# A change to a kernel

A Trainium2 kernel in raw Bass. Each change is traced through the code before it is run; then its result is given, and at the end why.

## The inputs

From the reference program:

~~~python
D_MODEL = 2048
BATCH = 1
SEQ = 512
DEPTH = 1
GLA_HEADS = 4
GLA_KEY_WIDTH = D_MODEL // 2
GLA_VAL_WIDTH = D_MODEL
GLA_DK = GLA_KEY_WIDTH // GLA_HEADS
GLA_DV = GLA_VAL_WIDTH // GLA_HEADS
GLA_GATE_RANK = 16
GLA_GATE_NORMALIZER = 16.0
GLA_CHUNK = 64
CONV_CHANNELS = D_MODEL
CONV_KERNEL = 31
PEER_HEADS = 8
PEER_N_KEYS = 128
PEER_N_EXPERTS = PEER_N_KEYS * PEER_N_KEYS
PEER_DKEY = 256
PEER_HALF = PEER_DKEY // 2
PEER_TOPK = 16
PEER_TOKEN_BLOCK = 128
EPS = 1e-6
IN_SIZES = (GLA_KEY_WIDTH, GLA_KEY_WIDTH, GLA_VAL_WIDTH, GLA_VAL_WIDTH,
            GLA_GATE_RANK, GLA_GATE_RANK, 2 * CONV_CHANNELS, D_MODEL, D_MODEL)
IN_WIDTH = 2 * GLA_KEY_WIDTH + 2 * GLA_VAL_WIDTH + 2 * GLA_GATE_RANK + 2 * CONV_CHANNELS + 2 * D_MODEL
kernel_name = "hybrid_gla_conformer_peer_encoder"
_drawn_inputs = setup_inputs
def setup_inputs(seed: int = 0) -> dict:
    key = jax.random.key(seed)
    ks = jax.random.split(key, 24)
    L, D = DEPTH, D_MODEL
    def nrm(k, shape, scale):
        return jax.random.normal(k, shape, jnp.float32) * scale
    return {
        "x": nrm(ks[0], (BATCH, SEQ, D), 1.0),
        "norm1_g": 1.0 + nrm(ks[1], (L, D), 0.02),
        "w_in": nrm(ks[2], (L, D, IN_WIDTH), D ** -0.5),
        "gla_gk_fwd_w": nrm(ks[3], (L, GLA_GATE_RANK, GLA_KEY_WIDTH), GLA_GATE_RANK ** -0.5),
        "gla_gk_fwd_b": nrm(ks[4], (L, GLA_KEY_WIDTH), 0.1),
        "gla_gk_bwd_w": nrm(ks[5], (L, GLA_GATE_RANK, GLA_KEY_WIDTH), GLA_GATE_RANK ** -0.5),
        "gla_gk_bwd_b": nrm(ks[6], (L, GLA_KEY_WIDTH), 0.1),
        "gla_onorm_g": 1.0 + nrm(ks[7], (L, GLA_HEADS, GLA_DV), 0.02),
        "gla_w_o": nrm(ks[8], (L, GLA_VAL_WIDTH, D), GLA_VAL_WIDTH ** -0.5),
        "conv_w": nrm(ks[9], (L, CONV_KERNEL, CONV_CHANNELS), CONV_KERNEL ** -0.5),
        "conv_b": nrm(ks[10], (L, CONV_CHANNELS), 0.01),
        "conv_ln_g": 1.0 + nrm(ks[11], (L, CONV_CHANNELS), 0.02),
        "conv_ln_b": nrm(ks[12], (L, CONV_CHANNELS), 0.01),
        "conv_w_pw2": nrm(ks[13], (L, CONV_CHANNELS, D), CONV_CHANNELS ** -0.5),
        "w_out": nrm(ks[14], (L, D, D), D ** -0.5),
        "norm2_g": 1.0 + nrm(ks[15], (L, D), 0.02),
        "peer_w_q": nrm(ks[16], (L, D, PEER_HEADS * PEER_DKEY), D ** -0.5),
        "peer_keys": nrm(ks[17], (L, PEER_HEADS, 2, PEER_N_KEYS, PEER_HALF), PEER_HALF ** -0.5),
        "peer_u": nrm(ks[18], (L, PEER_N_EXPERTS, D), D ** -0.5),
        "peer_v": nrm(ks[19], (L, PEER_N_EXPERTS, D), PEER_HEADS ** -0.5),
        "final_norm_g": 1.0 + nrm(ks[20], (D,), 0.02),
    }
def setup_inputs(seed=0):
    import zlib
    import numpy as np
    out = dict(_drawn_inputs(seed))
    spreads = {}
    factors = {'gla_gk_fwd_b': 3.084,
     'gla_gk_bwd_b': 3.06,
     'gla_onorm_g': 46.358,
     'conv_b': 4.042,
     'conv_ln_g': 40.974,
     'conv_ln_b': 80.518,
     'final_norm_g': 23.715,
     'norm2_g': 15.858}
    for name, (base, spread) in spreads.items():
        noise = np.random.default_rng([zlib.crc32(name.encode()), seed]).standard_normal(out[name].shape)
        drawn = base * np.exp(spread * noise) if base else spread * noise
        out[name] = __import__('jax').numpy.asarray(drawn.astype(out[name].dtype))
    for name, factor in factors.items():
        out[name] = (out[name] * factor).astype(out[name].dtype)
    return out
~~~

## The kernel

This version passes the check below. Parts that the changes do not touch are left out, as marked.

~~~python
import concourse.bass as bass
from concourse import mybir
from contextlib import ExitStack
import numpy as np
P = 128
F32 = mybir.dt.float32
U32 = mybir.dt.uint32
I32 = mybir.dt.int32
ALU = mybir.AluOpType
ACT = mybir.ActivationFunctionType
AX = mybir.AxisListType
D = 2048
T = 512
KT = D // P
NB = T // P
HEADS = 4
DK = 256
DV = 512
MT = DK // P
RANK = 16
TAPS = 31
PAD = TAPS // 2
EPS = 1e-6
PH = 8
# ... lines 25 to 40 left out
KEEP = P - PAD
TN = T1 - PAD
TILE = 2048
# ... lines 44 to 49 stand in the diff
SB_MB0 = SB_MA0 + 32
SB_OUT0 = SB_MB0 + 32
SB_WQ0 = SB_OUT0 + 16
# ... lines 53 to 69 left out
WHOLE = WHOLE_UNITS * TOP
# ... lines 71 to 120 left out
class Chain:
    def __init__(self, eng, sem):
        self.eng, self.sem, self.n = eng, sem, 0
    def enter(self):
        self.start = self.n
    def leave(self):
        self.wait()
        self.eng.sem_inc(self.sem, self.start - self.n)
# ... lines 129 to 137 left out
def hold(eng, sem, value, passed):
    eng.wait_ge(sem, value)
    eng.sem_inc(passed, 1)
def hybrid_block(nc, x, x_t, col_rows, w_in, w_v, w_ga, w_gb, w_gk, gk_f_w, gk_b_w, w_o, w_oq, w_pw2, w_pwq, w_out, norm2_g, w_q,
# ... lines 142 to 145 left out
    with ctx:
        def sb(name, shape, dt=F32):
            return ctx.enter_context(nc.sbuf_tensor(name, shape, dt))
        def sem(name):
            return ctx.enter_context(nc.semaphore(name))
        def view(t, off, *shape):
            n = 1
            for s in shape:
                n *= s
            a = t[:, off:off + n]
            if len(shape) == 2:
                a = a.rearrange("p (a b) -> p a b", b=shape[1])
            elif len(shape) == 3:
                a = a.rearrange("p (a b c) -> p a b c", b=shape[1], c=shape[2])
            return a
        arena_h = sb("arena_h", [P, KT * T])
        arena_o = sb("arena_o", [P, KT * T])
        YB = KT * T
        YB = KT * T
        RU, MG = YB, YB + 2 * SLOTS * D
        SG = MG + 4096
        arena_c = sb("arena_c", [P, SG + 1932])
        wring = sb("wring", [P, RING * TILE])
# ... lines 169 to 175 left out
        ones_d = gate_all[:, PH:2 * PH, :].rearrange("p u k -> p (u k)")
        hT = view(arena_h, 0, KT, T)
        h2T = view(arena_h, 0, KT, T)
        oT = view(arena_o, 0, KT, T)
        x2 = view(arena_o, 0, KT, T)
# ... lines 181 to 188 stand in the diff
            for d in shape:
                n *= d
            a = view(arena_c, o_[0], *shape)
            o_[0] += n
            return a
        qT = take(MT, T)
        kT = take(MT, T)
        v_tok = take(NB, DV)
# ... lines 197 to 199 left out
        pair_w = take(NB, T)
# ... lines 201 to 204 left out
        t_e = take(T)
        sq_o = take(NB, T)
        rstd_o = take(T)
        dec = take(4, 4)
        dif = take(4)
        later = take(P)
# ... lines 211 to 217 stand in the diff
        tmp0 = view(arena_c, RU + 4096, 512)
        mg0 = view(arena_c, RU + 6144, 4, 512)
        rstd0 = view(arena_c, RU + 1792, P)
# ... lines 221 to 312 left out
        def landed(n):
            if n < WHOLE:
                return uv_ready[n % SLOTS], 16 * (n // SLOTS + 1)
            s, turn = (n - WHOLE) % SLOTS2, (n - WHOLE) // SLOTS2 + 1
# ... lines 317 to 328 left out
        ps = [ctx.enter_context(nc.psum_tensor(f"bank{n}", [P, 512], F32)) for n in range(8)]
# ... lines 330 to 337 left out
        w_in_slot = [sem(f"w_slot{s}") for s in range(RING)]
        w_used = sem("w_used")
# ... lines 340 to 344 left out
        n1_mm = sem("n1_mm")
        n1_ms = sem("n1_ms")
        n1_root = sem("n1_root")
# ... lines 348 to 363 stand in the diff
        sc_done = sem("sc_done")
        o_mm = sem("o_mm")
        o_sum = sem("o_sum")
        o_ms = sem("o_ms")
        o_root = sem("o_root")
        o_added = sem("o_added")
        o_stat = sem("o_stat")
# ... lines 371 to 378 left out
        og0 = dict(mm=sem("og0_mm"), sig=sem("og0_sig"), used=sem("og0_used"))
        og1 = dict(mm=sem("og1_mm"), sig=sem("og1_sig"), used=sem("og1_used"))
        ln0, ln1 = ({what: sem(f"ln{n}_{what}")
# ... lines 382 to 389 left out
        out0 = dict(mm=sem("out0_mm"), free=sem("out0_free"))
        out1 = dict(mm=sem("out1_mm"), free=sem("out1_free"))
        out2 = dict(mm=sem("out2_mm"), free=sem("out2_free"))
# ... lines 393 to 436 left out
        def slot_all(n):
            return wring[:, (n % RING) * TILE:(n % RING + 1) * TILE]
        def w_tile(n):
# ... lines 440 to 445 stand in the diff
        def reach_flat(m, first, count):
            at = m * NB * NB + first
            return reach[:, at:at + count, :].rearrange("p b t -> p (b t)")
        @block.sync
        def _(sp):
            sp.dma_start(cols[:], col_rows).then_inc(cols_in, 16)
            sp.dma_start(wgk, w_gk).then_inc(wgk_in, 16)
            for c in range(4):
                sp.dma_start(hT[:, 4 * c:4 * c + 4, :], x_t[:, 4 * c:4 * c + 4, :]).then_inc(x_in[c], 16)
            def load(n, i, per, src):
                hold(sp, w_used, i * per + (n + 1), sp_passed)
                sp.dma_start(slot_all(n), src).then_inc(w_in_slot[n % RING], 16)
            def loads(n, i, per, w, at, count):
                for m in range(count):
                    load(n + m, i, per, piece(w, at + m))
# ... lines 461 to 467 stand in the diff
                    loads(first + 2, i, 4, w_val, i * 2 + o_val, 2)
            def row_loads(first, w, o):
                with sp.Fori(0, KT // 4) as i:
                    loads(first, i, 4, w, i * 4 + o, 4)
# ... lines 472 to 525 left out
        def _(pool):
            G = nc.gpsimd
            G.memset(ident[:], 0.0).then_inc(const_step, 1)
# ... lines 529 to 531 left out
            G.memset(ones_d, 1.0 / D).then_inc(consts, 1)
            G.memset(later, 1.0).then_inc(const_step, 1)
# ... lines 534 to 536 left out
            G.memset(reset, 1.0).then_inc(const_step, 1)
            pool.wait_ge(const_step, 3)
            G.memset(reset.rearrange("p (c t) -> p c t", t=P)[:, :, 0:1], 0.0).then_inc(consts, 1)
            G.iota(iota_i, pattern=[[1, TOP]], base=0, channel_multiplier=0).then_inc(const_step, 1)
            pool.wait_ge(const_step, 4)
            G.tensor_copy(iota16[:], iota_i).then_inc(consts, 1)
            for b in range(NB2):
                G.iota(row_base_i[:, b:b + 1], pattern=[[1, 1]], base=b * P * PITCH, channel_multiplier=PITCH)\
# ... lines 545 to 550 stand in the diff
                pool.wait_ge(idx_ready, U + 1)
                for k in range(TOP):
                    n = U * TOP + k
                    pool.wait_ge(row_used, n + 1)
# ... lines 555 to 572 left out
        def _(act):
            A = nc.scalar.activation
            for c in range(4):
                act.wait_ge(x_in[c], 16)
                for m in range(2):
                    two_of = slice(4 * c + 2 * m, 4 * c + 2 * m + 2)
                    A(sq_x[:, two_of, :], hT[:, two_of, :], ACT.Square).then_inc(n1_sq, 1)
            act.wait_ge(n1_ms, 1)
            A(rstd_x, rstd_x, ACT.Sqrt).then_inc(n1_root, 1)
# ... lines 582 to 591 stand in the diff
                    bias = cols[:, bass.ds(h * MT + (8 * (u // 2) + u % 2), 1), R_GK]
                    A(t_abs, ps[u][:], ACT.Abs, bias=bias).then_inc(z_exp, 1)
                    act.wait_ge(z_exp, h * 8 + (2 * u + 1))
                    A(t_abs, t_abs, ACT.Exp, scale=-1.0).then_inc(z_exp, 1)
                    act.wait_ge(z_exp, h * 8 + (2 * u + 2))
                    A(t_abs, t_abs, ACT.Ln, bias=1.0).then_inc(z_ln, 1)
                    act.wait_ge(z_dif, h * 4 + (u + 1))
                    A(t_e, t_d, ACT.Exp, scale=1.0 / 16 if fwd else -1.0 / 16).then_inc(z_dec, 1)
                    A(dec[:, u, 0:3], dif[:, 0:3], ACT.Exp, scale=1.0 / 16).then_inc(z_dec, 1)
# ... lines 601 to 609 stand in the diff
                for e in range(NB):
                    act.wait_ge(o_mm, h * 4 + (e + 1))
                    A(sq_o[:, e, :], ps[e][:], ACT.Square).then_inc(o_sum, 1)
                act.wait_ge(o_ms, h + 1)
                A(rstd_o, rstd_o, ACT.Sqrt).then_inc(o_root, 1)
            def two(bank, w):
# ... lines 616 to 624 left out
            act.dma_start(gbc2, norm2_g.broadcast_to([P, D])).then_inc(gbc_in, 16)
            act.dma_start(keysT, keys.rearrange("p (h n) -> p h n", n=NK)).then_inc(keys_in, 16)
            def og0_silu(n):
                act.wait_ge(og0["mm"], n + 1)
# ... lines 629 to 642 left out
            def ln_out(ln, t, lo, hi):
                A(cv[:, t, lo:hi], cv[:, t, lo:hi], ACT.Silu, bias=cols[:, t, R_LB:R_LB + 1],
                  scale=cols[:, t, R_LG:R_LG + 1]).then_inc(ln["act"], 1)
# ... lines 646 to 654 left out
            for g in range(4):
                act.wait_ge(mg0_tr, g + 1)
                A(mgT0[:, 4 * g:4 * g + 4, :], by_tile(ps[2 + g][:]), ACT.Copy).then_inc(mg0_ev, 1)
# ... lines 658 to 662 left out
            def norm2_out(b):
                for g in range(4):
# ... lines 665 to 667 left out
                    A(dst[:, 4 * g:4 * g + 4, :],
                      ps[n % 8][:].rearrange("p (k t) -> p k t", t=P), ACT.Copy).then_inc(n2_ev, 1)
            def queries_out(hg, m, nb, qh):
                for c in range(2):
                    act.wait_ge(pq_mm, hg * 2 + (c + 1))
                    A(qh[:, c, 0:nb * P], ps[4 * m + c][:, 0:nb * P], ACT.Copy).then_inc(pq_ev, 1)
            def scores_out(hg, m, nb, scores, scale=1.0):
                for c in range(2):
                    act.wait_ge(s_mm, hg * 2 + (c + 1))
                    A(scores(c), ps[4 * m + 2 + c][:, 0:nb * NK].rearrange("p (b n) -> p b n", n=NK),
                      ACT.Copy, scale=scale).then_inc(s_ev, 1)
# ... lines 679 to 684 left out
            def expert(U, k):
# ... lines 686 to 694 left out
                A(act_w[:, one], act_g[:, one], ACT.Copy, scale=gate_all[:, bass.ds(U, 1), k]).then_inc(w_ready, 1)
# ... lines 696 to 712 left out
            def first_taps(j):
                act.wait_ge(pair["glu1"]["use"], 2 * j + 4)
                for m in range(2):
                    t = 2 * j + m
                    A(cv[:, t, P:T], upad1[:, m, 0:T1], ACT.Identity, bias=cols[:, t, R_CB:R_CB + 1],
                      scale=cols[:, t, R_CW:R_CW + 1]).then_inc(tap1, 1)
            def og1_silu(j, s):
                for m in range(2):
                    act.wait_ge(og1["mm"], 4 * j + 2 * s + m + 1)
                    bank = ps[4 + 2 * s + m][:, 0:T1]
# ... lines 723 to 839 left out
            def gains_load():
                act.wait_ge(mix1_free, 1)
                act.dma_start(gbc_f, final_g.rearrange("(a d) -> a d", a=1).broadcast_to([P, D])).then_inc(gbc_in, 16)
            def dots_out(g):
# ... lines 844 to 847 left out
                for b in range(NB2):
                    A(dots_sb[:, m, b * 512:b * 512 + 512], ps[4 + 2 * m + b][:], ACT.Copy).then_inc(u_ev, 1)
# ... lines 850 to 852 left out
            for s in range(2, STEPS):
                if s >= len(EARLY):
                    expert(s // TOP, s % TOP)
                if s >= WHOLE:
# ... lines 857 to 860 left out
                    A(diag1[:, s % SLOTS, :], ident[:], ACT.Copy, scale=act_w[:, k:k + 1]).then_inc(diag1_ready, 1)
# ... lines 862 to 875 left out
            for q in (2, 3):
                part = slice(q * 512, (q + 1) * 512)
                A(y_last[:, part], y_last[:, part], ACT.Copy, scale=small[:, 63:64]).then_inc(fin_y_act, 1)
        @block.vector
        def _(dve):
# ... lines 881 to 886 left out
            for name, p in pair.items():
                dve.sem_inc(p["use"], 1 if name == "glu0" else 2)
            dve.sem_inc(og1["used"], 4)
            for o in (out0, out1):
                dve.sem_inc(o["free"], 2)
            dve.sem_inc(out2["free"], 4)
            dve.sem_inc(row_used, SLOTS)
            dve.sem_inc(u_ev, 4)
# ... lines 895 to 908 left out
            V.tensor_scalar(rstd_x, ps[0][:], EPS, None, ALU.add).then_inc(n1_ms, 1)
            dve.wait_ge(n1_root, 1)
            chain.step(V.reciprocal(rstd_x, rstd_x))
            for k in range(KT):
                if k % 4 == 0:
# ... lines 914 to 925 stand in the diff
                    dve.wait_ge(z_exp, h * 8 + (2 * u + 1))
                    chain.step(V.tensor_scalar(t_l, ps[u][:], bias, 0.0, ALU.add, ALU.min))
                    dve.wait_ge(z_ln, h * 4 + (u + 1))
                    chain.step(V.tensor_tensor(t_l, t_l, t_abs, ALU.subtract))
                    chain.step(V.tensor_tensor_scan(t_b, reset, t_l, 0.0, ALU.mult, ALU.add))
                    b3 = t_b.rearrange("p (c t) -> p c t", t=P)
                    src = b3
                    if d:
                        chain.step(V.tensor_tensor(t_l, t_b, t_l, ALU.subtract))
                        src = t_l.rearrange("p (c t) -> p c t", t=P)
                    ref = src[:, :, REF]
                    chain.mark(V.tensor_tensor(t_d.rearrange("p (c t) -> p c t", t=P), src,
                                               src[:, :, REF:REF + 1].broadcast_to([P, NB, P]), ALU.subtract))
                    chain.step(V.tensor_tensor(dif, b3[:, :, P - 1], ref, ALU.subtract))
# ... lines 940 to 946 stand in the diff
                        q_all = q_back[:, m, :].rearrange("p (c t) -> p c t", t=P)
                    chain.mark(V.tensor_tensor(q_all, qT[:, m, :].rearrange("p (c t) -> p c t", t=P),
                                               t_e.rearrange("p (c t) -> p c t", t=P), ALU.mult))
                    chain.wait()
                    V.tensor_tensor(km[:, d, m, :], kT[:, m, :], t_d, ALU.mult).then_inc(z_qk, 1)
                    for lag in (1, 2, 3):
# ... lines 953 to 960 left out
                            step = dec[:, u, lag - 1:3]
                        ins = V.tensor_tensor(far, near, step.unsqueeze(2).broadcast_to([P, n, P]), ALU.mult)
                        if lag < 3:
# ... lines 964 to 969 stand in the diff
                        .then_inc(sc_done, 1)
                for e in range(1, NB):
                    dve.wait_ge(o_sum, h * 4 + (e + 1))
                    ins = V.tensor_tensor(sq_o[:, 0, :], sq_o[:, 0, :], sq_o[:, e, :], ALU.add)
                    if e < NB - 1:
                        chain.step(ins)
# ... lines 976 to 982 stand in the diff
                    V.scalar_tensor_tensor(oT[:, bass.ds(h * 4 + e, 1), :].rearrange("p a t -> p (a t)"), ps[e][:],
                                           cols[:, bass.ds(h * 4 + e, 1), R_ON], rstd_o, ALU.mult, ALU.mult)\
                        .then_inc(ot_ev, 1)
                chain.leave()
            def by_two(bank, w):
                return ps[bank][:, 0:2 * w].rearrange("p (m t) -> p m t", t=w)
            dve.sem_inc(pair["glu0"]["use"], 1)
# ... lines 990 to 1019 left out
            def og0_scale(n):
                dve.wait_ge(og0["sig"], n + 1)
                dst = oT[:, 2 * n:2 * n + 2, 0:P]
                V.tensor_tensor(dst, by_two(n, P), dst, ALU.mult).then_inc(og0["used"], 1)
            def add_tiles(first):
# ... lines 1025 to 1027 left out
                V.tensor_tensor(sq0[:, 0, :], sq0[:, 0, :], sq0[:, 1, :], ALU.add).then_inc(ln0["added"], 1)
            def merge0(n):
# ... lines 1030 to 1035 left out
                if n >= 4:
                    V.tensor_tensor(mg0[:, n - 4, :], tmp0, mg0[:, n - 4, :], ALU.add).then_inc(mg0_done, 1)
# ... lines 1038 to 1050 left out
            V.tensor_scalar(rstd0, ps[1][:, 0:P], EPS, None, ALU.add).then_inc(ln0["ms"], 1)
# ... lines 1052 to 1061 left out
            for g in range(4):
                dve.wait_ge(out0["mm"], g + 1)
                dst = x2[:, 4 * g:4 * g + 4, 0:P]
                V.tensor_tensor(dst, by_tile(ps[g % 2][:]), dst, ALU.add).then_inc(out0["free"], 1)
# ... lines 1066 to 1069 left out
            def norm2_mean(b):
                dve.wait_ge(n2_sum, b + 1)
                mean_square(36 + b, 32 + b, D).then_inc(n2_ms, 1)
            def norm2(b, gain):
                dve.wait_ge(n2_root, b + 1)
                chain.step(inverse(44 + b, 40 + b))
                V.scalar_tensor_tensor(block_of(h2, b), block_of(x2, b), small[:, 44 + b:45 + b],
                                       gain, ALU.mult, ALU.mult).then_inc(n2_h, 1)
# ... lines 1078 to 1096 left out
            def topk_parts(first, count, nb, scores, w, place_in):
                vals, best, ee, es, idxf = w["vals"], w["best"], w["ee"], w["es"], w["idxf"]
                def halves(b):
# ... lines 1100 to 1235 left out
                    V.tensor_tensor(dst, val, sigm2, ALU.mult).then_inc(p["use"], 1)
                else:
                    chain.step(V.tensor_tensor(sigm2, val, sigm2, ALU.mult))
                    V.tensor_tensor(dst, sigm2, dst, ALU.add).then_inc(p["use"], 1)
# ... lines 1240 to 1338 left out
            def final_means(blocks):
                for b in blocks:
                    dve.wait_ge(fin_sum, b + 1)
                    mean_square(52 + b, 48 + b, D).then_inc(fin_ms, 1)
            def final_scale(blocks):
                for b in blocks:
# ... lines 1345 to 1348 left out
                    V.scalar_tensor_tensor(by_tile(y_ready[b]), block_of(x2, b), small[:, 60 + b:61 + b],
                                           by_tile(gbc_f), ALU.mult, ALU.mult).then_inc(fin_y, 1)
# ... lines 1351 to 1389 left out
            for q in (2, 3):
                V.scalar_tensor_tensor(by_tile(sum_last[:, (q - 2) * 512:(q - 1) * 512]), by_tile(v_part(end, q, 1)),
                                       act_w[:, TOP - 1:TOP], x2[:, 4 * q:4 * q + 4, (NB - 1) * P:NB * P],
                                       ALU.mult, ALU.add).then_inc(fin_last, 1)
# ... lines 1394 to 1398 left out
            def gain_of(q):
                part = slice(q * 512, (q + 1) * 512)
                dve.wait_ge(fin_part, q + 3)
                V.tensor_tensor(y_last[:, part], ps[q][:], gbc_f[:, part], ALU.mult).then_inc(fin_gain, 1)
# ... lines 1403 to 1405 left out
            mean_square(55, 51, D).then_inc(fin_ms, 1)
# ... lines 1407 to 1411 left out
            V.tensor_scalar(y_last[:, 0:D // 2], y_last[:, 0:D // 2], small[:, 63:64], None, ALU.mult).then_inc(fin_y, 1)
        @block.tensor
        def _(pe):
            M = nc.tensor.matmul
# ... lines 1416 to 1421 left out
                    last.then_inc(done, 1)
            def tile_ready(n, i=None, per=0):
                if i is None:
# ... lines 1425 to 1431 stand in the diff
                return M(ps[0][:], ones_d, sq_x[:, (0, 4, 8, 12, 14)[n], :], start=n == 0, stop=n == 4)
# ... lines 1433 to 1439 stand in the diff
            gate_ranks(1)
            for n in range(4):
                square_sum(n)
# ... lines 1443 to 1445 left out
            def project(slot, act_in, bank, lo=0, hi=T, at=0, normed=None):
                for k in range(KT):
                    if normed:
                        pe.wait_ge(normed, k + 1)
                    last = M(ps[bank][:, at:at + hi - lo], w_tile(slot)[:, k, :], act_in[:, k, lo:hi],
                             start=k == 0, stop=k == KT - 1)
                    if k == 0:
                        last.then_inc(w_used, 1)
                return last
            def scores(h, j):
                def part(bank, lo, hi, d, moving):
                    for m in range(MT):
                        last = M(ps[bank][:, lo:hi], km[:, d, m, j * P:j * P + P], moving(m),
                                 start=m == 0, stop=m == MT - 1)
                    return last
# ... lines 1461 to 1500 stand in the diff
                    scores(h, j)
                for e in range(NB):
                    for j in range(NB):
                        if e == 0:
                            pe.wait_ge(sc_done, h * 4 + (j + 1))
                        last = M(ps[e][:], v_tok[:, j, e * P:e * P + P], pair_w[:, j, :],
                                 start=j == 0, stop=j == NB - 1)
                    last.then_inc(o_mm, 1)
# ... lines 1509 to 1514 left out
            def pairs(name, first, val_in, lo, hi, base=0):
                p = pair[name]
                with pe.Fori(0, KT // 4) as i:
                    for m in range(2):
                        pe.wait_ge(p["use"], i * 2 + (base + m + 1))
                        two_tiles(first + 4 * m, i, 8, hT, 4 + 2 * m, lo, hi).then_inc(p["gate"], 1)
                        two_tiles(first + 4 * m + 2, i, 8, val_in, 5 + 2 * m, lo, hi).then_inc(p["val"], 1)
            pairs("glu0", SB_GLU0, hT, 0, GL)
            for n in range(8):
                if n == 4:
                    pe.wait_ge(pair["glu0"]["use"], 2 + 8)
                two_tiles(SB_OG0 + 2 * n, None, 0, hT, n, 0, P).then_inc(og0["mm"], 1)
            pe.wait_ge(og0["used"], 1)
            pe.wait_ge(ln0["added"], 1)
            M(ps[0][:, 0:P], ones_d, sq0[:, 0, :], start=True, stop=True).then_inc(ln0["sum"], 1)
            def columns(first, i, per, tokens, bank):
                for s in range(4):
                    tile_ready(first + s, i, per)
                    for k in range(QUART):
                        kk = s * QUART + k
                        last = M(ps[bank][:], tokens[:, kk, 0:P], w_quart(s)[:, k, :],
                                 start=kk == 0, stop=kk == KT - 1)
                        if k == 0:
                            last.then_inc(w_used, 1)
                return last
            def groups0(first, val_in, base):
                p = pair["m0"]
                for n in range(4):
                    m = n % 2
                    pe.wait_ge(p["use"], base + n + 1)
                    columns(first + 8 * n, None, 0, hT, 4 + 2 * m).then_inc(p["gate"], 1)
                    columns(first + 8 * n + 4, None, 0, val_in, 5 + 2 * m).then_inc(p["val"], 1)
                    if base + n == 0:
                        pe.wait_ge(ln0["added"], 2)
                        M(ps[1][:, 0:P], ones_d, sq0[:, 0, :], start=True, stop=True).then_inc(ln0["sum"], 1)
# ... lines 1550 to 1560 left out
            def project_out(i, first, lhs, nb, bank0, out, ready=None):
                for g in range(2):
                    for s in range(4):
# ... lines 1564 to 1566 left out
                        for k in range(QUART):
                            kk = s * QUART + k
                            for b in range(nb):
# ... lines 1570 to 1573 left out
                                if k == 0 and b == 0:
                                    last.then_inc(w_used, 1)
                                if kk == KT - 1:
                                    last.then_inc(out["mm"], 1)
# ... lines 1578 to 1596 left out
            def out0_group(g):
                for s in range(4):
# ... lines 1599 to 1601 left out
                    for k in range(QUART):
                        kk = s * QUART + k
# ... lines 1604 to 1723 left out
            def dot_group(first, i, per, m, count):
                pe.wait_ge(u_ev, count)
                for t in range(2):
                    tile_ready(first + t, i, per)
                    for k in range(QUART):
                        kk = t * QUART + k
# ... lines 1730 to 1752 left out
            def sums(n):
# ... lines 1754 to 1763 left out
            for s in range(WHOLE, STEPS):
# ... lines 1765 to 1774 left out
                if 0 <= first < 2 * KT:
                    for step in range(first, first + QUERY_STEP):
                        c, kk = step // KT, step % KT
# ... lines 1778 to 1823 left out
def kernel(**inputs):
# ... lines 1825 to 1831 left out
    for name in _INS:
        a = np.ascontiguousarray(inputs[name])
        arrays["in_" + name] = a
        args.append(nc.dram_tensor("in_" + name, a.shape, mb.dt.from_np(a.dtype), kind="ExternalInput").ap())
# ... lines 1836 to 1843 left out
~~~

## The check

Each version is built for the chip and then run in the instruction-level simulator with its race detector on. The run must end, and the outputs must be finite and agree with the reference within bounds. A version can fail by a data race, a semaphore race, a deadlock, NaN or inf, wrong values, a read of memory that it has not written, or a refusal by the build. The simulator fills memory that was never written with NaN and refuses most reads of bytes that still belong to an earlier tile. The race detector takes semaphore waits and drains, with what follows from them, as order. Queue order serves between TensorE's matmuls and transposes, except in the row-tile case below; on another engine it does not order a compute instruction's write after an earlier compute instruction's read, whatever the distance. It also counts as data races, when nothing orders them, two engines on one PSUM bank and 32-partition quadrant, reads included; two matmuls from different row tiles of one tiling mode into one bank and quadrant; and two Pool instructions in which different Q7 cores both read or both write the same 16 partitions, the cores being counted from each operand's start partition. A wait on an engine's compute instruction covers its earlier compute instructions. Most reads of SBUF or PSUM bytes last written under another tensor's name are refused, padding included.

## Change 1, to the kernel above

~~~diff
--- before.py
+++ after.py
@@ -44,6 +44,12 @@
 RING = 4
 QUART = KT // 4
 HEAD_TILES = 8
+HALF_TILE = TILE // 2
+(P1, P2, P5, P6, P3, P7, P4) = range(7)
+(E1, E5) = (1, 2)
+(U2, C11, C12_PART, C12, U3, C22, C21) = range(1, 8)
+PRODUCTS, COPIES, ADDS = 21, 6, 21
+SUMS = 16
 SB_GLU0 = HEADS * HEAD_TILES
 SB_OG0 = SB_GLU0 + 32
 SB_MA0 = SB_OG0 + 16
@@ -181,8 +187,6 @@
         cv = view(arena_c, 0, KT, T)
         h2 = view(arena_c, 0, KT, T)
         sq_x = view(arena_c, 0, KT, T)
-        rstd_x = view(arena_c, SG, T)
-        wgk = view(arena_c, SG + T, KT, 32 + RANK)
         o_ = [0]
         def take(*shape):
             n = 1
@@ -211,7 +215,16 @@
         reset = take(T)
         gkw = take(DK)
         glow = take(T)
-        assert o_[0] <= SG, o_[0]
+        h_1, h_2, h_3, h_4 = (take(KT // 2, T // 2) for _ in range(4))
+        q_s4, k_s1 = take(HALF_TILE), take(HALF_TILE)
+        assert o_[0] <= SG + 1932, o_[0]
+        q_s1, q_s2 = (view(arena_o, (KT - 4) * T + n * HALF_TILE, HALF_TILE) for n in range(2))
+        pair_flat = pair_w.rearrange("p j t -> p (j t)")
+        k_s2, k_s4 = (pair_flat[:, n * HALF_TILE:(n + 1) * HALF_TILE] for n in range(2))
+        sum_sets = ((q_s1, q_s2, q_s4), (k_s1, k_s2, k_s4))
+        sq_flat = sq_o.rearrange("p e t -> p (e t)")
+        rstd_x = sq_flat[:, 0:T]
+        wgk = sq_flat[:, T:T + KT * (32 + RANK)].rearrange("p (k r) -> p k r", r=32 + RANK)
         sig0 = view(arena_c, RU, 2, 2, GL)
         upad0 = view(arena_c, RU + 600, 2, P + 2 * PAD)
         sigm0 = view(arena_c, RU + 1024, 2, 512)
@@ -348,16 +361,16 @@
         n1_done = sem("n1_done")
         glow_mm = sem("glow_mm")
         glow_done = sem("glow_done")
-        q_mm = sem("q_mm")
-        q_ev = sem("q_ev")
+        mm = sem("mm")
+        copied = sem("copied")
         z_mm = sem("z_mm")
         z_exp = sem("z_exp")
         z_ln = sem("z_ln")
         z_dif = sem("z_dif")
         z_dec = sem("z_dec")
         z_qk = sem("z_qk")
-        v_mm = sem("v_mm")
-        v_ev = sem("v_ev")
+        w_sum = sem("w_sum")
+        summed = sem("summed")
         z_reach = sem("z_reach")
         sc_mm = sem("sc_mm")
         sc_ev = sem("sc_ev")
@@ -440,6 +453,25 @@
             return view(wring, (n % RING) * TILE, KT, P)
         def w_quart(n):
             return view(wring, (n % RING) * TILE, QUART, 512)
+        def token_half(t):
+            return slice(t * (T // 2), (t + 1) * (T // 2))
+        def quarter_of(which, j, t):
+            if which == 2:
+                return v_tok[:, 2 * t:2 * t + 2, j * (DV // 2):(j + 1) * (DV // 2)]
+            return (qT, kT)[which][:, j, token_half(t)]
+        def in_bank(which, bank):
+            if which == 2:
+                return ps[bank][:].rearrange("p (b c) -> p b c", c=DV // 2)
+            return ps[bank][:, 0:T // 2]
+        SCALES = (DK ** -0.5, 1.0, 1.0)
+        def bank_of(which, product):
+            return 4 + (7 * which + product + 3) % 4
+        def product_count(h, which, product):
+            return h * PRODUCTS + (7 * which + product + 1)
+        def weight_half(slot, first):
+            return wring[:, slot * TILE + first * HALF_TILE:slot * TILE + (first + 1) * HALF_TILE]
+        def weight_cols(slot, j):
+            return w_quart(slot)[:, :, j * (DV // 2):(j + 1) * (DV // 2)]
         def reached(m, first, count):
             at = m * NB * NB + first
             return reach[:, at:at + (count - 1) * (NB + 1) + 1:NB + 1, :]
@@ -461,7 +493,8 @@
             with sp.Fori(0, HEADS) as h:
                 loads(0, h, HEAD_TILES, w_in, h * 2 + WQ, 2)
                 loads(2, h, HEAD_TILES, w_in, h * 2 + WK, 2)
-                loads(4, h, HEAD_TILES, w_v, h * 4, 4)
+                for n, quart in enumerate((0, 2, 1, 3)):
+                    loads(4 + n, h, HEAD_TILES, w_v, h * 4 + quart, 1)
             def pair_loads(first, w_gate, o_gate, w_val, o_val):
                 with sp.Fori(0, KT // 2) as i:
                     loads(first, i, 4, w_gate, i * 2 + o_gate, 2)
@@ -545,6 +578,38 @@
                     .then_inc(const_step, 1)
             pool.wait_ge(const_step, 6)
             G.tensor_copy(row_base, row_base_i).then_inc(consts, 1)
+            def weight_sums(n, set_of, a11, a12, a21, a22):
+                s1, s2, s4 = set_of
+                G.tensor_tensor(s1, a21, a22, ALU.add).then_inc(w_sum, 1)
+                pool.wait_ge(w_sum, n + 1)
+                G.tensor_tensor(s2, s1, a11, ALU.subtract).then_inc(w_sum, 1)
+                pool.wait_ge(w_sum, n + 2)
+                G.tensor_tensor(s4, a12, s2, ALU.subtract).then_inc(w_sum, 1)
+                G.tensor_tensor(a21, a11, a21, ALU.subtract).then_inc(w_sum, 1)
+            def by_cols(a):
+                return a.rearrange("p (k c) -> p k c", c=DV // 2)
+            for h in range(HEADS):
+                turn = 2 * h + 1
+                for which in range(2):
+                    slot = 2 * which
+                    pool.wait_ge(w_in_slot[slot], 16 * turn)
+                    pool.wait_ge(w_in_slot[slot + 1], 16 * turn)
+                    if h:
+                        if which == 0:
+                            pool.wait_ge(mm, product_count(h - 1, 2, P3))
+                        else:
+                            pool.wait_ge(o_mm, h * 4)
+                    weight_sums(h * SUMS + 4 * which, sum_sets[which],
+                                weight_half(slot, 0), weight_half(slot, 1),
+                                weight_half(slot + 1, 0), weight_half(slot + 1, 1))
+                for chunk in range(2):
+                    slot = 2 * chunk
+                    pool.wait_ge(w_in_slot[slot], 16 * (turn + 1))
+                    pool.wait_ge(w_in_slot[slot + 1], 16 * (turn + 1))
+                    pool.wait_ge(mm, product_count(h, chunk, P3))
+                    weight_sums(h * SUMS + 8 + 4 * chunk, [by_cols(a) for a in sum_sets[chunk]],
+                                weight_cols(slot, 0), weight_cols(slot + 1, 0),
+                                weight_cols(slot, 1), weight_cols(slot + 1, 1))
             def column(idx, m, k):
                 return bass.IndirectOffsetOnAxis(ap=idx[:, m, k:k + 1], axis=0)
             for U in range(WHOLE_UNITS):
@@ -582,10 +647,13 @@
             with act.Fori(0, HEADS) as h:
                 act.dma_start(gkw[0:RANK, :], gk_f_w[0][:, bass.ds(h * DK, DK)]).then_inc(gkw_in, 16)
                 act.dma_start(gkw[32:32 + RANK, :], gk_b_w[0][:, bass.ds(h * DK, DK)]).then_inc(gkw_in, 16)
-                for n in range(4):
-                    act.wait_ge(q_mm, h * 4 + (n + 1))
-                    dst = qT[:, n, :] if n < 2 else kT[:, n - 2, :]
-                    A(dst, ps[4 + n][:], ACT.Copy, scale=DK ** -0.5 if n < 2 else 1.0).then_inc(q_ev, 1)
+                def copy_out(which, product, j, t):
+                    act.wait_ge(mm, product_count(h, which, product))
+                    A(quarter_of(which, j, t), in_bank(which, bank_of(which, product)), ACT.Copy, scale=SCALES[which])\
+                        .then_inc(copied, 1)
+                for which in range(2):
+                    copy_out(which, P1, 0, 0)
+                    copy_out(which, P5, 1, 1)
                 for u in range(4):
                     fwd = u < 2
                     act.wait_ge(z_mm, h * 4 + (u + 1))
@@ -601,9 +669,9 @@
                     act.wait_ge(z_dec, h * 12 + (3 * u + 2))
                     A(t_d, t_d, ACT.Exp, scale=-1.0 / 16 if fwd else 1.0 / 16).then_inc(z_dec, 1)
                     act.wait_ge(z_qk, h * 4 + (u + 1))
-                for b in range(NB):
-                    act.wait_ge(v_mm, h * 4 + (b + 1))
-                    A(v_tok[:, b, :], ps[4 + b][:], ACT.Copy).then_inc(v_ev, 1)
+                    if u == 2:
+                        copy_out(2, P1, 0, 0)
+                copy_out(2, P5, 1, 1)
                 for j in range(NB):
                     act.wait_ge(sc_mm, h * 4 + (j + 1))
                     A(pair_w[:, j, :], ps[j][:], ACT.Copy).then_inc(sc_ev, 1)
@@ -914,12 +982,41 @@
                     dve.wait_ge(glow_mm, k // 4 + 1)
                 V.scalar_tensor_tensor(hT[:, k, :], hT[:, k, :], cols[:, k, R_N1:R_N1 + 1], rstd_x,
                                        ALU.mult, ALU.mult).then_inc(n1_done, 1)
+            lower, upper = hT[:, 0:KT // 2, :], hT[:, KT // 2:KT, :]
+            dve.wait_ge(n1_done, KT)
+            V.tensor_tensor(h_1, lower[:, :, token_half(1)], lower[:, :, token_half(0)], ALU.subtract).then_inc(n1_done, 1)
+            dve.wait_ge(n1_done, KT + 1)
+            V.tensor_tensor(h_2, upper[:, :, token_half(1)], h_1, ALU.subtract).then_inc(n1_done, 1)
+            V.tensor_tensor(h_3, upper[:, :, token_half(1)], lower[:, :, token_half(1)], ALU.subtract).then_inc(n1_done, 1)
+            dve.wait_ge(n1_done, KT + 3)
+            V.tensor_tensor(h_4, upper[:, :, token_half(0)], h_2, ALU.subtract).then_inc(n1_done, 1)
             for d in range(2):
                 rank = slice(32 * d, 32 * d + RANK)
-                V.tensor_tensor(glow[rank, :], ps[6][rank, :], rstd_x[rank, :], ALU.mult).then_inc(glow_done, 1)
+                V.tensor_tensor(glow[rank, :], ps[1][rank, :], rstd_x[rank, :], ALU.mult).then_inc(glow_done, 1)
             dve.wait_ge(consts, 6)
             with dve.Fori(0, HEADS) as h:
                 chain.enter()
+                def add_product(which, n, product, other, to):
+                    dve.wait_ge(mm, product_count(h, which, product))
+                    V.scalar_tensor_tensor(quarter_of(which, *to), in_bank(which, bank_of(which, product)), SCALES[which],
+                                           quarter_of(which, *other), ALU.mult, ALU.add).then_inc(summed, 1)
+                    dve.wait_ge(summed, h * ADDS + (7 * which + n))
+                def add_quarter(which, n, other, to, source):
+                    V.tensor_tensor(quarter_of(which, *to), quarter_of(which, *source), quarter_of(which, *other), ALU.add)\
+                        .then_inc(summed, 1)
+                    dve.wait_ge(summed, h * ADDS + (7 * which + n))
+                def add_out(which):
+                    dve.wait_ge(copied, h * COPIES + (2 * which + E1))
+                    add_product(which, U2, P6, (0, 0), (1, 0))
+                    add_product(which, C11, P2, (0, 0), (0, 0))
+                    dve.wait_ge(copied, h * COPIES + (2 * which + E5))
+                    add_quarter(which, C12_PART, (1, 0), (0, 1), (1, 1))
+                    add_product(which, C12, P3, (0, 1), (0, 1))
+                    add_product(which, U3, P7, (1, 0), (1, 0))
+                    add_quarter(which, C22, (1, 0), (1, 1), (1, 1))
+                    add_product(which, C21, P4, (1, 0), (1, 0))
+                add_out(0)
+                add_out(1)
                 for u in range(4):
                     d, m = u // 2, u % 2
                     bias = cols[:, bass.ds(h * MT + (8 * d + m), 1), R_GK]
@@ -940,7 +1037,6 @@
                     chain.step(V.tensor_tensor(dif[:, 0:3], dif[:, 0:3], src[:, 1:4, REF], ALU.add))
                     V.tensor_scalar(t_d, t_d, CLAMP, -CLAMP, ALU.min, ALU.max).then_inc(z_dif, 1)
                     dve.wait_ge(z_dec, h * 12 + (3 * u + 3))
-                    dve.wait_ge(q_ev, h * 4 + 4)
                     if d == 0:
                         q_all = reached(m, 0, NB)
                     else:
@@ -964,6 +1060,7 @@
                             chain.step(ins)
                         else:
                             ins.then_inc(z_reach, 1)
+                add_out(2)
                 for j in range(NB):
                     hold(dve, sc_ev, h * 4 + (j + 1), dve_passed)
                     V.copy_predicated(pair_w[:, j, j * P:j * P + P], later.bitcast(U32), ps[4 + j][:, 0:P])\
@@ -976,7 +1073,7 @@
                     else:
                         ins.then_inc(o_added, 1)
                 dve.wait_ge(o_stat, h + 1)
-                V.tensor_scalar(rstd_o, ps[7][:], float(D) / DV, EPS, ALU.mult, ALU.add).then_inc(o_ms, 1)
+                V.tensor_scalar(rstd_o, ps[6][:], float(D) / DV, EPS, ALU.mult, ALU.add).then_inc(o_ms, 1)
                 dve.wait_ge(o_root, h + 1)
                 chain.step(V.reciprocal(rstd_o, rstd_o))
                 for e in range(NB):
@@ -1425,7 +1522,7 @@
                     pe.wait_ge(w_in_slot[n % RING], 16 * (n // RING + 1))
                 else:
                     pe.wait_ge(w_in_slot[n % RING], i * (16 // RING * per) + 16 * (n // RING + 1))
-            pe.sem_inc(w_used, RING - 1)
+            pe.sem_inc(w_used, RING)
             pe.wait_ge(consts, 2)
             def square_sum(n):
                 pe.wait_ge(n1_sum, n + 1)
@@ -1433,7 +1530,7 @@
             def gate_ranks(c):
                 pe.wait_ge(x_in[c], 16)
                 for k in range(4 * c, 4 * c + 4):
-                    last = M(ps[6][0:32 + RANK, :], wgk[:, k, :], hT[:, k, :], start=k == 0, stop=k == KT - 1)
+                    last = M(ps[1][0:32 + RANK, :], wgk[:, k, :], hT[:, k, :], start=k == 0, stop=k == KT - 1)
                 last.then_inc(glow_mm, 1)
             pe.wait_ge(wgk_gain, 1)
             gate_ranks(0)
@@ -1461,40 +1558,103 @@
                 part(j, j * P, T, 0, lambda m: reach_flat(m, NB * j + j, NB - j))
                 if j:
                     part(j, 0, j * P, 1, lambda m: reach_flat(m, NB * j, j))
-                pe.wait_ge(v_ev, h * 4 + (j + 1))
+                pe.wait_ge(summed, h * ADDS + (14 + (U2, C12, U3, C21)[j]))
                 part(4 + j, 0, P, 1, lambda m: q_back[:, m, j * P:j * P + P]).then_inc(sc_mm, 1)
             def heads_sum(h):
                 pe.wait_ge(o_added, h + 1)
-                M(ps[7][:], ones_d, sq_o[:, 0, :], start=True, stop=True).then_inc(o_stat, 1)
+                M(ps[6][:], ones_d, sq_o[:, 0, :], start=True, stop=True).then_inc(o_stat, 1)
+            halves = hT[:, 0:KT // 2, :], hT[:, KT // 2:KT, :]
+            def seven(which, waits, weights, sums, product):
+                first = []
+                for n, (w, tokens) in enumerate((
+                        (weights[0], halves[0][:, :, token_half(0)]), (weights[1], halves[1][:, :, token_half(0)]),
+                        (sums[0], h_1), (sums[1], h_2), (sums[2], halves[1][:, :, token_half(1)]),
+                        (weights[2], h_3), (weights[3], h_4))):
+                    waits(n)
+                    first.append(product(w, tokens, bank_of(which, n), n))
+                return first
             for h in range(HEADS):
-                for n in range(2 * MT):
-                    tile_ready(n, h, HEAD_TILES)
-                    if h == 0 and n == 2:
-                        pe.wait_ge(glow_done, 2)
-                    if h and n == 3:
+                def half_product(weights, act_in, bank, n, normed=False):
+                    for k in range(KT // 2):
+                        if normed and n < 2:
+                            pe.wait_ge(n1_done, n * (KT // 2) + k + 1)
+                        last = M(ps[bank][:, 0:T // 2], weights[:, k * P:(k + 1) * P], act_in[:, k, :],
+                                 start=k == 0, stop=k == KT // 2 - 1)
+                        if k == 0:
+                            first = last
+                    last.then_inc(mm, 1)
+                    return first
+                def v_product(weights, act_in, bank, n):
+                    for b in range(2):
+                        for k in range(KT // 2):
+                            if b == 0 and k % QUART == 0 and n < 2:
+                                tile_ready(4 + n + 2 * (k // QUART), h, HEAD_TILES)
+                            elif b == 0 and k % QUART == 0 and n != P4:
+                                pe.wait_ge(w_sum, h * SUMS + (8 + k + (n - 1)))
+                            last = M(ps[bank][:, b * (DV // 2):(b + 1) * (DV // 2)], act_in[:, k, b * P:b * P + P],
+                                     weights[k // QUART][:, k % QUART, :], start=k == 0, stop=k == KT // 2 - 1)
+                            if (b, k) == ((0, 0) if n == P1 else (1, QUART)):
+                                freed = last
+                    last.then_inc(mm, 1)
+                    return freed
+                def copied_by(which, n):
+                    pe.wait_ge(copied, h * COPIES + (2 * which + n))
+                def added_by(which, n):
+                    pe.wait_ge(summed, h * ADDS + (7 * which + n))
+                def columns_wait(which, n):
+                    if n in (P1, P4):
+                        tile_ready(2 * which + n // P4, h, HEAD_TILES)
+                    elif n != P2:
+                        pe.wait_ge(w_sum, h * SUMS + (4 * which + n - 1))
+                    if h == 0 and n >= 2 and n != P3:
+                        pe.wait_ge(n1_done, KT + (1, 2, 0, 3, 4)[n - 2])
+                    if n == P3:
+                        copied_by(which, E1)
+                    if n == P7:
+                        added_by(which, C11)
+                    if n == P4:
+                        copied_by(which, E5)
+                def q_wait(n):
+                    columns_wait(0, n)
+                    if h and n == P2:
+                        heads_sum(h - 1)
+                    if h and n == P6:
                         pe.wait_ge(o_ms, h)
-                    project(n, hT, 4 + n, normed=n1_done if h + n == 0 else None).then_inc(q_mm, 1)
-                    if h and n == 0:
-                        heads_sum(h - 1)
+                def k_wait(n):
+                    columns_wait(1, n)
+                    if n < 4:
+                        added_by(0, (U2, C12, U3, C21)[n])
+                def v_wait(n):
+                    if n < 4:
+                        added_by(1, (U2, C12, U3, C21)[n])
+                    if n == P3:
+                        copied_by(2, E1)
+                    if n == P7:
+                        added_by(2, C11)
+                    if n == P4:
+                        copied_by(2, E5)
+                first = seven(0, q_wait, (weight_half(0, 0), weight_half(0, 1), weight_half(1, 0), weight_half(1, 1)),
+                              sum_sets[0], lambda *to: half_product(*to, normed=h == 0))
+                if h:
+                    first[P1].then_inc(w_used, 1)
+                first[P4].then_inc(w_used, 1)
+                first = seven(1, k_wait, (weight_half(2, 0), weight_half(2, 1), weight_half(3, 0), weight_half(3, 1)),
+                              sum_sets[1], half_product)
+                first[P4].then_inc(w_used, 2)
                 pe.wait_ge(gkw_in, h * 32 + 32)
+                pe.wait_ge(glow_done, 2)
                 if h:
                     pe.wait_ge(ot_ev, h * 4)
                 for u in range(4):
                     rank = slice(32 * (u // 2), 32 * (u // 2) + RANK)
                     M(ps[u][:], gkw[rank, (u % 2) * P:(u % 2) * P + P], glow[rank, :],
                       start=True, stop=True).then_inc(z_mm, 1)
-                pe.wait_ge(q_ev, h * 4 + 4)
-                for s in range(4):
-                    tile_ready(4 + s, h, HEAD_TILES)
-                    for k in range(QUART):
-                        kk = s * QUART + k
-                        for b in range(NB):
-                            last = M(ps[4 + b][:], hT[:, kk, b * P:b * P + P], w_quart(s)[:, k, :],
-                                     start=kk == 0, stop=kk == KT - 1)
-                            if k == 0 and b == 0:
-                                last.then_inc(w_used, 1)
-                            if kk == KT - 1:
-                                last.then_inc(v_mm, 1)
+                first = seven(2, v_wait, [[weight_cols(n, j), weight_cols(n + 2, j)] for n, j in
+                                          ((0, 0), (1, 0), (0, 1), (1, 1))],
+                              [[sum_sets[n][i].rearrange("p (k c) -> p k c", c=DV // 2) for n in range(2)]
+                               for i in range(3)], v_product)
+                first[P1].then_inc(w_used, 1)
+                first[P4].then_inc(w_used, 3)
                 pe.wait_ge(z_qk, h * 4 + 4)
                 pe.wait_ge(z_reach, h * 4 + 4)
                 for j in range(NB):
~~~

### Trace

1. Hunks in order.
- Constants: product order P1,P2,P5,P6,P3,P7,P4 = 0..6; add order U2..C21 = 1..7; 21 products, 6 copies, 21 adds and 16 weight sums per head.
- Arena: `rstd_x` and `wgk` move into `sq_o`; `h_1..h_4`, `q_s4` and `k_s1` are taken; `q_s1,q_s2` lie in arena_o tiles 12..15; `k_s2,k_s4` lie in `pair_w`.
- Semaphores: `q_mm,q_ev,v_mm,v_ev` give way to `mm,copied,w_sum,summed`.
- Helpers: quarters, banks 4..7, weight halves.
- SP: value quarts load in the order 0,2,1,3.
- Pool: weight sums, with a21 overwritten in its slot.
- ACT: six copies per head.
- DVE: token sums, `add_out`; glow reads bank 1; the statistic reads bank 6; the `q_ev` wait goes.
- PE: `w_used` starts at 4; seven products each for q, k and v.

2. Is the algebra right? B11, B21 are lower/upper hT in token half 0; B12, B22 are those in half 1. `h_1`=B12-B11, `h_2`=B22-h_1, `h_3`=B22-B12, `h_4`=B21-h_2, the negative of the usual T4. Weights: s1=a21+a22, s2=s1-a11, s4=a12-s2, a21 becomes a11-a21. `add_out`: (1,0)=P1+P6; (0,0)=P1+P2; (0,1)=P5+U2, then +P3; (1,0)+=P7; (1,1)+=U3; (1,0)+=P4. With the sign of `h_4` the last add gives C21. SCALES multiplies each PSUM term once. Correct.

3. Value layout. Slots 0..3 hold quarts 0,2,1,3. `weights[k // QUART]` takes slots n and n+2: slots 0,2 are rows 0..7, slots 1,3 are rows 8..15. Chunk sums pair slots (0,1) and (2,3), matching lower with upper. Output b fills 256 columns, and `quarter_of(2,...)` takes two token blocks by 256 columns. The second `start` clears bits, not data, by the Trainium skill's PSUM page; b=0 is already complete.

4. Space. qT,kT,v_tok 4096; the omitted names are read from use: km 2048, q_back 1024, reach 4096, giving 11264. pair_w reaches 13312; four T-long temporaries 15360; t_e 15872; sq_o 17920; rstd_o, dec, dif, later 18580; reset, gkw, glow 19860; h sums 28052; two halves 30100. SG+1932 is 14220+4096*SLOTS, thus 30604 if SLOTS is 4. SLOTS and the four temporaries are left out, so the fit cannot be formed exactly. The arena allocation itself is unchanged. `sq_o` near 15872 lies above `sq_x` (0..8191), and rstd_x plus wgk need 1280 of its 2048 elements.

5. Does `Square` overwrite rstd_x or wgk early? It follows `o_mm`; PE has waited `glow_done` 2 before z matmuls and finished the wgk reads earlier. wgk is written by DMA and rstd_x by DVE before reading. Bank 1 is rewritten by z only after that same wait.

6. PSUM reuse. q uses 7,4,5,6,7,4,5; k 6,7,4,5,6,7,4; v 5,6,7,4,5,6,7. Within a set P3 waits E1, P7 waits C11, P4 waits E5, exactly the readers of its bank. k's first four wait q's U2,C12,U3,C21, readers of banks 6,7,4,5. v's first four wait k's same four, on 5,6,7,4. Scores on 4,5,6,7 wait v's U2,C12,U3,C21, which read those banks. `heads_sum` writes bank 6 before P2, and P6 waits `o_ms`. After the last head, glu0's pair on banks 6,7 needs use 2, raised by DVE after its loop. Every reuse has a reader wait.

7. Ring. At 4, loads 0..3 go. q P4's first matmul gives 5: load 4 reuses slot 0, since P7 waited `w_sum` 4. k P4's first gives 7: loads 5,6 reuse slots 1,2. v P1's first gives 8: load 7 reuses slot 3. v P4's matmul (b,k)=(1,4) gives 11: slots 0,1,2 are finished, and loads 8,9,10 follow. Head 1's P1 gives 12 for load 11. At the end 4+7+24=35, equal to the old 3+32, so later waits keep their meaning. The tensor-engine page says matmuls complete in program order.

8. Does Pool's a21 write race its own earlier read? `pool.wait_ge(w_sum, n + 1)` stands between s1 and it. s2 to s4 has the n+2 wait. P5,P6,P3,P7 wait for 1,2,3,4 in q, plus 4 in k. Value thresholds are 9..12 for chunk 0 and 13..16 for chunk 1. P1,P2,P4 read only tiles left unaltered. Pool waits turn 2h+1, then 2h+2; each reload is gated by a PE product that already needed Pool's sums.

9. Sum buffers. Value chunk 0 rewrites the q set after q P3; chunk 1 rewrites the k set after k P3. P5,P6,P3 are the set's readers and P3 is last. The next head's q sums wait v P3. Its k sums wait `o_mm` h*4, which covers pair_w reads. ACT writes pair_w after `sc_mm`, behind v's products. Head 3 writes oT tiles 12..15 after its q and v products. Ordered.

10. Removed `q_ev`, `v_ev`: DVE waits each add, C21 included, before reading qT/kT. ACT's next-head copies follow `z_qk`, so DVE's reads are finished; DVE's adds follow `copied`. v_tok copies follow the earlier `o_mm`. The o products follow `summed` C21, count 21 of the head, covering C22. At head 0 qT overlays sq_x, but `mm` follows the square matmuls.

11. Cycle? ACT copies v P1 after u=2 and P5 after u=3; PE issued z before v, and the u loop needs no value product. v P3 waits E1; P7 waits DVE C11, which needs P1,P6,P2; P4 waits E5. k P6 waits q C21, reachable after q P4. Pool's k sums need load 3 or 11, released by q P1. Value slot 1 needs k P4, whose sums precede it on Pool. No cycle, first head or later.

12. Head 0 tokens: P1 waits n1_done 1..8, P2 9..16. P5,P6,P7,P4 wait 17,18,19,20, the increments of h_1,h_2,h_3,h_4. DVE waits 16, 17 and 19 between dependents. P3 reads plain hT, complete by then.

13. Legality. Pool touches only SBUF; each DVE scalar op has one PSUM input; matmuls are 128 by 256 inside one bank; all outputs are fp32. q/k views are [P,256], value views [P,2,256]. `then_inc` for `w_used` and `mm` sits on different matmuls. The semaphore count is unchanged.

14. Nothing found fails. The riskiest access is Pool's overwrite of a21 in the DMA ring; `pool.wait_ge(w_sum, n + 1)` and P7's w_sum wait close it. Left over are the unseen arena size and rounding from the extra fp32 sums. A pass is expected.

Verdict before the run: it passes the check (chance of passing: 86 in 100).

### Result

The version passed the check. It also gave the right result on a Trainium2 chip.

## Why change 1 passed

A near version failed with a data race:

~~~text
PsumBankConflict: PSUM bank conflict (core 0): DVE READ(bank6) and the earlier PE WRITE(bank6) both use PSUM bank 6, partitions 0-31, and nothing orders them: the earlier instruction is PE instruction #53 and engine DVE is only synchronized with PE instructions through #21.
Prior Instruction I-15915 :  PE Matmult out=[dt.float32@bank6_set:[[512, 128], [1, 256]]] in=[dt.float32@arena_c_set+23700:[[30604, 128], [1, 256]], dt.float32@arena_o_set+8064:[[8192, 128], [1, 128]]] start_tensor_calc=False stop_tensor_calc=True tile_size=(128, 128) tile_position=(0, 0)  update:S[mm]++1
[cut]
~~~

From that version to this one (the hunks that bear on the fault; 2 others are left out):

~~~diff
--- before.py
+++ after.py
@@ -993,5 +993,5 @@
             for d in range(2):
                 rank = slice(32 * d, 32 * d + RANK)
-                V.tensor_tensor(glow[rank, :], ps[6][rank, :], rstd_x[rank, :], ALU.mult).then_inc(glow_done, 1)
+                V.tensor_tensor(glow[rank, :], ps[1][rank, :], rstd_x[rank, :], ALU.mult).then_inc(glow_done, 1)
             dve.wait_ge(consts, 6)
             with dve.Fori(0, HEADS) as h:
@@ -1531,5 +1531,5 @@
                 pe.wait_ge(x_in[c], 16)
                 for k in range(4 * c, 4 * c + 4):
-                    last = M(ps[6][0:32 + RANK, :], wgk[:, k, :], hT[:, k, :], start=k == 0, stop=k == KT - 1)
+                    last = M(ps[1][0:32 + RANK, :], wgk[:, k, :], hT[:, k, :], start=k == 0, stop=k == KT - 1)
                 last.then_inc(glow_mm, 1)
             pe.wait_ge(wgk_gain, 1)
~~~

The easiest place to break was the bank that holds the gate ranks. DVE reads it in `V.tensor_tensor(glow[rank, :], ps[1][rank, :], ...)`, queued after the four token sums. PE does not wait for that read before its new products: at head 0, P6 waits `n1_done` 18, raised by `h_2`, and `pe.wait_ge(glow_done, 2)` stands only after the q and k products.

In the near version the ranks lay in `ps[6]`. The message's matmul reads arena_c+23700 = 21908 + 7·256, the last tile of `h_2`, and arena_o+8064 = 7168 + 7·128, the last of `q_s2`. It is head 0's q P6, and `bank_of(0, 3)` is 6. The DVE read is likely the glow line; the message does not print it. P6 could collide with the read or overwrite the ranks first.

Here the ranks are in bank 1, outside the product banks 4 to 7. Bank 1's next printed writer is the z matmul at u=1, behind `pe.wait_ge(glow_done, 2)`. The rule on one bank and partition quadrant comes from the check's terms and the message; the Trainium skill's PSUM page gives the same hazard on the chip. The near version's harm on a chip is not run; this version also gave the right result on a chip.

The trace in hindsight. Step 5 decided it: bank 1 is rewritten by z only after the `glow_done` wait. Step 6 gives the product banks, and they recount correctly. Two statements in step 11 are false. The first is "the u loop needs no value product": ACT runs `copy_out(2, P1, 0, 0)` after u=2, so its u=3 work stands behind value P1. No cycle follows, since PE issues value P1 after the z matmuls without waiting for the u loop. The second is "load 3 or 11, released by q P1". Load 3 needs `w_used` 4, which `pe.sem_inc(w_used, RING)` gives at the start; only load 11, needing 12, is released by head 1's q P1. Step 7 has this right, and no cycle follows from it.

Step 4 rested on left-out lines, SLOTS and the four temporaries. The near version's message prints a row of 30604, which makes SLOTS 4, and its offset fits `h_1` at 19860, so 30100 fits. The result settles that doubt and the rounding doubt for the check's inputs.

To carry over. When new matmul products rotate through PSUM banks, list every older result still waiting in those banks and check that a wait on its reader stands before the first product that reuses the bank, not merely before a later consumer.
